# A change to a kernel

A Trainium2 kernel in Tile. Each change is traced through the code before it is run; then its result is given, and at the end why.

## The inputs

From the reference program:

~~~python
D_MODEL = 1024
BATCH = 1
SEQ = 1024
DEPTH = 1
DEC_BATCH = 8
DEC_SEQ = 1
PAST_LEN = 8192
PAGE_SIZE = 128
SB_HEADS = 8
SB_HEAD_DIM = 64
SB_WIDTH = SB_HEADS * SB_HEAD_DIM
SB_BLOCK = 128
SB_BIAS_INIT = -8.0
GLA_HEADS = 4
GLA_HEAD_K = 64
GLA_HEAD_V = 128
GLA_K_WIDTH = GLA_HEADS * GLA_HEAD_K
GLA_V_WIDTH = GLA_HEADS * GLA_HEAD_V
GLA_GATE_RANK = 16
GLA_TAU = 16.0
GLA_CHUNK = 64
D_FF = 4 * D_MODEL
ALPHA = (2.0 * DEPTH) ** 0.25
BETA = (8.0 * DEPTH) ** -0.25
LN_EPS = 1e-5
GN_EPS = 1e-6
IN_SPLITS = (SB_WIDTH, SB_WIDTH, SB_WIDTH, GLA_K_WIDTH, GLA_K_WIDTH, GLA_V_WIDTH, GLA_V_WIDTH,
             GLA_GATE_RANK, D_MODEL, D_MODEL)
N_IN = 3 * SB_WIDTH + 2 * GLA_K_WIDTH + 2 * GLA_V_WIDTH + GLA_GATE_RANK + 2 * D_MODEL
kernel_name = "stickbreak_gla_deepnorm_adaln_step"
_first_inputs = setup_inputs
_narrow_inputs = setup_inputs
~~~

The reference program's inputs, by name, type and shape:

~~~text
x_prompt: float32 [1, 1024, 1024]
x_sample: float32 [8, 1, 1024]
cache_k: float32 [1, 640, 128, 8, 64]
cache_v: float32 [1, 640, 128, 8, 64]
state_gla: float32 [1, 8, 4, 64, 128]
page_table: int32 [8, 64]
c_prompt: float32 [1, 1024]
c_sample: float32 [8, 1024]
w_ada: float32 [1, 1024, 6144]
b_ada: float32 [1, 6144]
w_in: float32 [1, 1024, 5136]
sb_bias: float32 [1, 8]
w_gla_g2: float32 [1, 16, 256]
b_gla_g: float32 [1, 256]
gla_norm_g: float32 [1, 128]
w_up_a: float32 [1, 512, 1024]
w_up_b: float32 [1, 512, 1024]
w_o: float32 [1, 1024, 1024]
ln1_g: float32 [1, 1024]
ln1_b: float32 [1, 1024]
w_ff1: float32 [1, 1024, 4096]
w_ff2: float32 [1, 4096, 1024]
ln2_g: float32 [1, 1024]
ln2_b: float32 [1, 1024]
~~~

## The kernel

This version passes the check below. Parts that the changes do not touch are left out, as marked.

~~~python
import heapq
from contextlib import ExitStack
import numpy as np
import concourse.bass as bass
import concourse.tile as tile
from concourse import mybir
from concourse._compat import with_exitstack
F32 = mybir.dt.float32
F32R = mybir.dt.float32r
I32 = mybir.dt.int32
U8 = mybir.dt.uint8
AF = mybir.ActivationFunctionType
ALU = mybir.AluOpType
AX = mybir.AxisListType
PSUM = bass.MemoryType.PSUM
P = 128
D = 1024
T = 1024
NB = 8
HS = 8
DFF = 4096
ALPHA = 2.0 ** 0.25
LN_EPS = 1e-5
GN_EPS = 1e-6
C_Q, C_K, C_V = 0, 512, 1024
C_GQ, C_GK, C_GV, C_GR, C_GL = 1536, 1792, 2048, 2560, 3072
C_BA, C_BB = 3088, 4112
ADA_LAG, SLAG = 16.0, 3.0
K_PACE, K_LAG, V_LAG = 8.5, 4.0, 9.0
A_LAG, A_PACE, B_LAG, SG_MAX = 8.0, 2.0, 3.0, 5
N_HK, N_MID, N_RAW, N_W, N_KV = 8, 10, 3, 3, 3
class Flow:
    def __init__(self):
        self.t, self.q, self.n = 0.0, [], 0
    def spawn(self, gen, lag=0.0):
        heapq.heappush(self.q, (self.t + lag, self.n, gen, None))
        self.n += 1
    def one(self):
        due, n, gen, cond = heapq.heappop(self.q)
        self.t = max(self.t, due)
        if cond is not None and not cond():
            heapq.heappush(self.q, (self.t + 0.5, n, gen, cond))
            return
        w = next(gen, "end")
        if w != "end":
            lag, cond = (0.0, w) if callable(w) else (w or 0.0, None)
            heapq.heappush(self.q, (self.t + lag, n, gen, cond))
    def due(self, budget=1.5):
        until = self.t + budget
        polled = 0
        while self.q and self.q[0][0] <= min(self.t, until) and polled < 40:
            polled += 1
            self.one()
    def run(self, streams):
        wait = [None] * len(streams)
        idle = 0
        def ready(x):
            w = wait[x]
            return w is None or (w() if callable(w) else self.t >= w)
        while streams:
            for x in range(len(streams)):
                if ready(x):
                    break
            else:
                times = [w for w in wait if w is not None and not callable(w)]
                if times and (not self.q or self.q[0][0] > min(times)):
                    self.t = max(self.t, min(times))
                    continue
                idle += 1
                assert self.q and idle < 100000, "nothing left that could go on"
                self.one()
                continue
# ... lines 73 to 78 left out
            if w == "end":
                del streams[x], wait[x]
            else:
                wait[x] = w if callable(w) else self.t + w
            self.due()
    def drain(self):
        while self.q:
            self.one()
@with_exitstack
def tile_trunk_step(ctx: ExitStack, tc: tile.TileContext, i: dict, o: dict):
    nc = tc.nc
    V, S, G, E = nc.vector, nc.scalar, nc.gpsimd, nc.tensor
    cp = ctx.enter_context(tc.tile_pool(name="cp", bufs=1))
    sb = ctx.enter_context(tc.tile_pool(name="sb", bufs=1))
    ps = ctx.enter_context(tc.tile_pool(name="ps", bufs=1, space=PSUM))
    def hk(shape, name, dt=F32):
        return sb.tile(list(shape), dt, tag="hk", name=name, bufs=N_HK)
    def mid(shape, name, dt=F32):
        return sb.tile(list(shape), dt, tag="mid", name=name, bufs=N_MID)
    def fa(shape, name, dt=F32):
        return sb.tile(list(shape), dt, tag="fa", name=name, bufs=8)
    def b1(name):
        return sb.tile([P, 512], F32R, tag="b1", name=name, bufs=16)
    def b2(name):
        return sb.tile([P, 512], F32R, tag="b2", name=name, bufs=16)
    def small(shape, name, dt=F32):
        return sb.tile(list(shape), dt, tag="small", name=name, bufs=5)
    def lns(shape, name):
        return sb.tile(list(shape), F32, tag="lns", name=name, bufs=10)
    def raw(shape, name):
        return sb.tile(list(shape), F32, tag="raw", name=name, bufs=N_RAW)
    def kvt(shape, name):
        return sb.tile(list(shape), F32, tag="kv", name=name, bufs=N_KV)
    def dk(shape, name):
        return sb.tile(list(shape), F32, tag="dk", name=name, bufs=4)
    def p_mm(shape=(P, 512), name="pmm"):
        return ps.tile(list(shape), F32, tag="mm", name=name, bufs=2)
    def p_z(shape=(P, 512), name="pz"):
        return ps.tile(list(shape), F32, tag="z", name=name, bufs=2)
    def p_big(x, shape=(P, 512), name="pbig"):
        return (p_mm, p_z)[x % 2](shape, name)
    def p_tr(shape=(P, 512), name="ptr"):
        return ps.tile(list(shape), F32, tag="tr", name=name, bufs=2)
    flow = Flow()
    def mm(out, lhsT, rhs, start, stop, **kw):
        n = 1
        for x in out.shape[1:]:
            n *= x
        passes, m = (1, 128) if lhsT.dtype == F32R else (4, max(32, out.shape[0]))
        flow.t += max(0.03, n * passes / 2400.0 * (m / 128.0 if m < 128 else 1.0))
        return E.matmul(out, lhsT, rhs, start=start, stop=stop, **kw)
    def turn(out, in_, idn):
        flow.t += 0.11
        E.transpose(out, in_, idn)
    x_p = i["x_prompt"][0]
    x_s = i["x_sample"].rearrange("b t d -> (b t) d")
    w_ada, w_in = i["w_ada"][0], i["w_in"][0]
    w_up = (i["w_up_a"][0], i["w_up_b"][0])
    w_o, w_ff1, w_ff2 = i["w_o"][0], i["w_ff1"][0], i["w_ff2"][0]
    ck = i["cache_k"].rearrange("l n (g r) h d -> (l n g) (r h d)", r=4)
    cv = i["cache_v"].rearrange("l n (g r) h d -> (l n g) (r h d)", r=4)
    st0 = i["state_gla"][0]
    y_p = o["y_prompt"][0]
    y_s = o["y_sample"].rearrange("b t d -> (b t) d")
    nk_p = o["new_k_prompt"][0, 0].rearrange("t h d -> t (h d)")
    nv_p = o["new_v_prompt"][0, 0].rearrange("t h d -> t (h d)")
    ns_p = o["new_state_prompt"][0, 0]
    nk_s = o["new_k_sample"][0].rearrange("b t h d -> (b t) (h d)")
# ... lines 147 to 156 left out
    ident = cp.tile([P, P], F32, name="ident")
    G.memset(ident, 0.0)
    G.affine_select(ident, ident, [[-1, P]], ALU.not_equal, 1.0, base=0, channel_multiplier=1)
    sel = cp.tile([P, 8], F32, name="sel")
# ... lines 161 to 164 left out
    for c in range(2):
        t = cp.tile([P, 8], F32, name=f"sel2_{c}")
        V.tensor_tensor(t, ident[:, 32 * c : 32 * c + 8], ident[:, 64 + 32 * c : 72 + 32 * c], ALU.add)
        sel2.append(t)
    ones = cp.tile([P, P], F32, name="ones")
    V.memset(ones, 1.0)
    eps_ln = cp.tile([P, 1], F32, name="eps_ln")
    V.memset(eps_ln, LN_EPS)
    eps_gn = cp.tile([P, 1], F32, name="eps_gn")
    V.memset(eps_gn, GN_EPS)
    zcol = cp.tile([P, 1], F32, name="zcol")
    V.memset(zcol, 0.0)
    tri = cp.tile([P, P], F32, name="tri")
    G.memset(tri, 1.0)
    G.affine_select(tri, tri, [[-1, P]], ALU.is_gt, 0.0, base=0, channel_multiplier=1)
    invm = cp.tile([P, P], F32, name="invm")
# ... lines 181 to 185 left out
    gmask = cp.tile([P, 4, P], U8, name="gmask")
# ... lines 187 to 194 left out
    hmask = cp.tile([P, 512], U8, name="hmask")
    V.tensor_copy(hmask, hm_f)
    nat = cp.tile([P, 512], F32, name="nat")
# ... lines 198 to 203 left out
    bias_b = cp.tile([P, HS], F32, name="bias_b")
    nc.scalar.dma_start(bias_b, i["sb_bias"][0].partition_broadcast(P))
    nbias_b = cp.tile([P, HS], F32, name="nbias_b")
    V.tensor_scalar(nbias_b, bias_b, -1.0, None, ALU.mult)
    bias_c = cp.tile([P, 2], F32, name="bias_c")
# ... lines 209 to 211 left out
    gnorm = cp.tile([P, 1], F32, name="gnorm")
    nc.scalar.dma_start(gnorm, i["gla_norm_g"].rearrange("o (p u) -> (o p) u", u=1))
    bgla = cp.tile([P, 2], F32, name="bgla")
    nc.scalar.dma_start(bgla, i["b_gla_g"].rearrange("o (c p) -> (o p) c", p=P))
    wg2 = cp.tile([P, 256], F32, name="wg2")
    for q in range(4):
        nc.scalar.dma_start(wg2[32 * q : 32 * q + 16], i["w_gla_g2"][0])
    idx = cp.tile([P, NB * 16], I32, name="idx")
# ... lines 220 to 224 left out
    pid = cp.tile([P, 1], I32, name="pid")
# ... lines 226 to 229 left out
    def ln_stats(xs, n):
        st = lns([P, 2, 6], "st")
        for h in range(2):
            V.bn_stats(st[:n, h, :], xs[h][:n])
        mv = lns([P, 2], "mv")
        V.bn_aggr(mv[:n], st[:n].rearrange("p a b -> p (a b)"))
        rs = lns([P, 1], "rs")
        S.activation(rs[:n], mv[:n, 1:2], AF.Sqrt, bias=eps_ln[:n])
        V.reciprocal(rs[:n], rs[:n])
        return mv[:n, 0:1], rs[:n]
    def normed(dst, xs, n):
        mu, rs = ln_stats(xs, n)
        for h in range(2):
            V.tensor_scalar(dst[h][:n], xs[h][:n], mu, rs, ALU.subtract, ALU.mult)
    def split(src, hi, lo, eng=None):
        S.activation(hi, src, AF.Copy)
        (eng or G).tensor_tensor(lo, src, hi.bitcast(F32), ALU.subtract)
    def load_split(src_ap, a, b, name):
        r = raw([P, a, b], name)
        nc.sync.dma_start(r, src_ap)
        h = sb.tile([P, a, b], F32R, tag="whi", name=name + "h", bufs=N_W)
        lo = sb.tile([P, a, b], F32R, tag="wlo", name=name + "l", bufs=N_W)
        split(r, h, lo)
        return r, h, lo
    def w_cols(w, c0, n):
        return w[:, c0 : c0 + n].rearrange("(k p) c -> p k c", p=P)
    cT = cp.tile([P, 8, 32], F32, name="cT")
    V.memset(cT, 0.0)
    c9 = raw([9, D], "c9")
    nc.sync.dma_start(c9[0:1], i["c_prompt"])
    nc.sync.dma_start(c9[1:9], i["c_sample"])
    S.activation(c9, c9, AF.Silu)
    pt = p_tr([P, 8, 16], "pcT")
    for k in range(8):
        turn(pt[:, k, 0:9], c9[:, P * k : P * k + P], ident[0:9, 0:9])
    V.tensor_copy(cT[:, :, 0:9], pt[:, :, 0:9])
    done = set()
    adaT = cp.tile([P, 3, 4, 4, 9], F32, name="adaT")
    VEC = {"sh1": (0, 0), "sc1": (0, 2), "gt1": (1, 0), "sh2": (1, 2), "sc2": (2, 0), "gt2": (2, 2)}
    def ada_col(vec, k):
        g, j0 = VEC[vec]
        return adaT[:, g, k % 4, j0 + k // 4, 0:1]
    def ada_smp(vec):
        g, j0 = VEC[vec]
        return adaT[:, g, :, j0 : j0 + 2, 1:9].rearrange("p c j r -> p j c r")
    ada_acc = cp.tile([P, 512], F32, name="ada_acc")
    def ada(g):
        for j in range(4):
            c0 = 2048 * g + 512 * j
            nc.scalar.dma_start(ada_acc[32 * j : 32 * j + 32], i["b_ada"][0, c0 : c0 + 512].partition_broadcast(32))
        pa = p_mm(name="pa") if g == 0 else None
        for k in range(8):
            r = kvt([P, 2048], "ra")
            nc.sync.dma_start(r, w_ada[P * k : P * k + P, 2048 * g : 2048 * g + 2048])
            if g:
                yield ADA_LAG
                pa = p_tr(name="pa")
            for j in range(4):
                mm(
                    pa[32 * j : 32 * j + 32], cT[:, k, :], r[:, 512 * j : 512 * j + 512],
                    start=g > 0 or k == 0, stop=g > 0 or k == 7,
                )
            if g or k == 7:
                V.tensor_tensor(ada_acc, ada_acc, pa, ALU.add)
            if g:
                yield ADA_LAG
        adn = ada_acc
        pt = p_tr([P, 4, P], "pada")
# ... lines 298 to 303 left out
        if g in (0, 2):
            j0 = 2 if g == 0 else 0
            V.tensor_scalar(adaT[:, g, :, j0 : j0 + 2, :], adaT[:, g, :, j0 : j0 + 2, :], 1.0, None, ALU.add)
        if g in (1, 2):
            j0 = 0 if g == 1 else 2
            for j in range(2):
                jj = j0 + j
# ... lines 311 to 315 left out
    hsT = cp.tile([P, 8, 32], F32, name="hsT")
    V.memset(hsT, 0.0)
    def transposed(xts, evac):
        for k in range(8):
            pt = p_tr([P, 4, P], "pT")
            for t in range(4):
                turn(pt[:, t, :], xts[t][k // 4][:, P * (k % 4) : P * (k % 4) + P], ident)
            evac(k, pt.rearrange("p a b -> p (a b)"))
    def sample_T(xs, scale, shift, dst):
        pt = p_tr([P, 8, 8], "psT")
        for k in range(8):
            turn(pt[:, k, :], xs[k // 4][0:8, P * (k % 4) : P * (k % 4) + P], ident[0:8, 0:8])
        t = small([P, 2, 4, 8], "tsT")
        V.tensor_tensor(t, pt.rearrange("p (j c) r -> p j c r", j=2), scale, ALU.mult)
        V.tensor_tensor(dst[:, :, 0:8].rearrange("p (j c) r -> p j c r", j=2), t, shift, ALU.add)
    xnT = []
    ada0 = ada(0)
    for n in range(2):
        xts = []
        for t in range(4):
# ... lines 336 to 338 left out
            xw = sb.tile([P, D], F32, tag=("whi", "wlo")[t % 2], name="xw", bufs=N_W)
# ... lines 340 to 344 left out
        def evac(k, p, xk=xk):
            S.activation(xk[k], p, AF.Copy)
# ... lines 347 to 354 left out
    for n in range(2):
        for k in range(8):
            t = xnT[n][k]
            V.tensor_scalar(t, t, ada_col("sc1", k), ada_col("sh1", k), ALU.mult, ALU.add)
            split(t, hhi[k][n], hlo[k][n], V if n == 0 or k % 2 else G)
    sT = cp.tile([P, 41, 8], F32, name="sT")
    def proj_T(w, c, n):
        p = p_mm()
        m = c.stop - c.start
        for k in range(8):
            mm(p[:m], w[0][:, k, c], hhi[k][n], start=k == 0, stop=False)
            mm(p[:m], w[1][:, k, c], hhi[k][n], start=False, stop=False)
            mm(p[:m], w[0][:, k, c], hlo[k][n], start=False, stop=k == 7)
            if k % 2 and k < 7:
                yield
        return p[:m]
    def smp(r, n, slot, nat=None):
# ... lines 372 to 378 left out
        def rest():
            if slot is not None:
                p2 = p_tr([P, 8], "ps2")
                mm(p2[:n, 0:8], part[:, :n], sel, start=True, stop=True)
                S.activation(sT[:n, slot, :], p2[:n, 0:8], AF.Copy)
                done.add(("sT", slot))
            if nat is not None:
                p3 = p_tr([8, P], "ps3")
                mm(p3[:, :n], sel, part[:, :n], start=True, stop=True)
                nat(p3[:, :n])
            yield 0.0
        flow.spawn(rest(), SLAG)
    def nat_proj(c0, out, scr, nat, slot=None):
        def sums(part, cc):
            p3 = p_tr([8, 256], "ps3n")
            mm(p3, sel, part, start=True, stop=True)
            V.tensor_copy(nat[:, 256 * cc : 256 * cc + 256], p3)
            if slot is not None:
                p2 = p_tr([P, 2, 8], "pgv")
                for c in range(2):
                    mm(p2[:, c, :], part[:, P * c : P * c + P], sel, start=True, stop=True)
                V.tensor_copy(sT[:, slot + 2 * cc : slot + 2 * cc + 2, :], p2)
            done.add(("nats", c0, cc))
            yield 0.0
        for cc in range(2):
            c1 = c0 + 256 * cc
            ws = []
            pn = p_tr([P, 256], "pns")
            for kk in range(2):
                r, h, lo = load_split(
                    w_in[512 * kk : 512 * kk + 512, c1 : c1 + 256].rearrange("(k p) c -> p k c", p=P), 4, 256, "wn"
                )
                for k in range(4):
                    mm(pn[32 * k : 32 * k + 32], hsT[:, 4 * kk + k, :], r[:, k, :], start=kk == 0, stop=kk == 1)
                ws.append((h, lo))
            part = hk([P, 256], "partn")
            S.activation(part, pn, AF.Copy)
            flow.spawn(sums(part, cc), SLAG)
            for t in range(8):
                n, c = t // 4, slice(P * (t % 4), P * (t % 4) + P)
                p = p_big(t, [P, 256])
                for k in range(8):
                    h, lo = ws[k // 4]
                    mm(p, hhi[k][n][:, c], h[:, k % 4, :], start=k == 0, stop=False)
                    mm(p, hhi[k][n][:, c], lo[:, k % 4, :], start=False, stop=False)
                    mm(p, hlo[k][n][:, c], h[:, k % 4, :], start=False, stop=k == 7)
                    if k == 3:
                        yield
                vt = hk([P, 256], "vnat")
                S.activation(vt, p, AF.Copy)
                if out is not None:
                    nc.scalar.dma_start(out[P * t : P * t + P, 256 * cc : 256 * cc + 256], vt)
                nc.scalar.dma_start(scr[n][cc][P * (t % 4) : P * (t % 4) + P, :], vt)
                yield
            done.add(("nat", c0, cc))
# ... lines 434 to 436 left out
        def to_q(p, c=c):
            S.activation(q_nat[:, P * c : P * c + P], p, AF.Copy)
            done.add(("q", c))
        smp(r, P, None, to_q)
    osT = cp.tile([P, 4, 32], F32, name="osT")
    V.memset(osT, 0.0)
    def gather(src, b, j, name):
        t = kvt([P, 2048], name)
        G.indirect_dma_start(t, None, src, bass.IndirectOffsetOnAxis(ap=idx[:, 16 * b + j : 16 * b + j + 1], axis=0))
        return t
    def k_task():
        yield lambda: all(("q", c) in done for c in range(4))
        for b in range(NB):
# ... lines 450 to 452 left out
            qb = ps.tile([P, 512], F32, tag="qb", name="qb", bufs=1)
# ... lines 454 to 459 left out
    def k_dot(j, z, qb, kt):
        k3 = kt.rearrange("p (r c) -> p r c", c=512)
        V.tensor_tensor(k3, k3, qb[:, None, :].to_broadcast([P, 4, 512]), ALU.mult)
        V.tensor_reduce(z[:, :, :, j], kt.rearrange("p (r h d) -> p r h d", r=4, h=8), AX.X, ALU.add)
        yield 0.0
    def k_post(b, z):
# ... lines 466 to 493 left out
        col = sb.tile([P, 1], F32, tag="col", name="ccol", bufs=2)
# ... lines 495 to 504 left out
    def v_task(b, wT):
        if b:
            yield lambda: ("v", b - 1) in done
        va = ps.tile([P, 512], F32, tag="va", name="va", bufs=1)
        V.memset(va, 0.0)
        left = [16]
        def product(j, vt):
            for r in range(4):
                mm(
                    va[32 * r : 32 * r + 8], wT[:, r, j, :], vt[:, 512 * r : 512 * r + 512],
                    start=j == 0, stop=j == 15,
                )
            left[0] -= 1
            yield 0.0
        for j in range(16):
            vt = gather(cv, b, j, "vt")
            flow.spawn(product(j, vt), V_LAG)
            yield K_PACE if b < NB - 1 else 0.6 * K_PACE
        yield lambda: left[0] == 0
        done.add(("v", b))
        vz = hk([P, 512], "vz")
        V.memset(vz, 0.0)
        V.copy_predicated(vz, hmask, va)
        yield 5.0
        po = p_tr([P, 4], "posT")
        for c in range(4):
            mm(po[:, c : c + 1], vz[:, P * c : P * c + P], ones[:, 0:1], start=True, stop=True)
        V.tensor_copy(osT[:, :, b], po)
        if b == NB - 1:
            done.add("decode")
    def attn_block(hp, h2, t, qT, kT):
        h = 2 * hp + h2
        rg = slice(64 * h2, 64 * h2 + 64)
        n = P * (t + 1)
        outs = {}
        later = None
        for s0 in range(512 * ((n - 1) // 512), -1, -512):
            w = min(512, n - s0)
            sg, kp = hk([P, 512], "sg"), hk([P, 512], "kp")
            pz = p_z()
            mm(pz[:, :w], qT[t // 4][rg, P * (t % 4) : P * (t % 4) + P], kT[s0 // 512][rg, :w], start=True, stop=True)
            S.activation(sg[:, :w], pz[:, :w], AF.Sigmoid, bias=bias_b[:, h : h + 1], scale=0.125)
            S.activation(kp[:, :w], pz[:, :w], AF.Sigmoid, bias=nbias_b[:, h : h + 1], scale=-0.125)
            if later is None:
                G.tensor_tensor(sg[:, w - P : w], sg[:, w - P : w], tri, ALU.mult)
                G.tensor_tensor(kp[:, w - P : w], kp[:, w - P : w], tri, ALU.mult)
                G.tensor_tensor(kp[:, w - P : w], kp[:, w - P : w], invm, ALU.add)
            init = 1.0 if later is None else later[:, 0:1]
            V.tensor_tensor_scan(
                kp[:, 0:w][:, ::-1], kp[:, 0:w][:, ::-1], zcol.to_broadcast([P, w]), init, ALU.mult, ALU.max
            )
            V.tensor_tensor(sg[:, 0 : w - 1], sg[:, 0 : w - 1], kp[:, 1:w], ALU.mult)
# ... lines 557 to 561 left out
    def attn_proj(hp):
# ... lines 563 to 567 left out
        for n in range(2):
            p = yield from proj_T(ws["q"][1:], slice(0, P), n)
            S.activation(qT[n], p, AF.Copy)
            yield
        def to_k(p):
            k_n = small([8, P], "k_n")
            S.activation(k_n, p, AF.Copy)
            nc.scalar.dma_start(nk_s[:, P * hp : P * hp + P], k_n)
        smp(ws["k"][0], P, None, to_k)
        for n in range(2):
            p = yield from proj_T(ws["k"][1:], slice(0, P), n)
            S.activation(kT[n], p, AF.Copy)
            yield
        def k_out():
            for n in range(2):
                pt = p_tr([P, 4, P], "pkn")
                for t in range(4):
                    turn(pt[:, t, :], kT[n][:, P * t : P * t + P], ident)
                kn = hk([P, 4, P], "kn")
                S.activation(kn, pt, AF.Copy)
                nc.scalar.dma_start(
                    nk_p[512 * n : 512 * n + 512, P * hp : P * hp + P].rearrange("(t p) c -> p t c", p=P), kn
                )
                yield 2.0
            done.add(("k_out", hp))
        flow.spawn(k_out(), 4.0)
        flow.spawn(attn_task(hp, qT, kT), 4.0)
    live = [0]
    def attn_task(hp, qT, kT):
        yield lambda: ("nat", C_V, hp // 2) in done
        vp = [mid([P, 4, P], f"vp{x}") for x in range(2)]
        for x in range(2):
            c0 = P * (hp % 2)
            nc.sync.dma_start(vp[x], d_v[x][hp // 2][:, c0 : c0 + P].rearrange("(t p) c -> p t c", p=P))
        for t in range(8):
            ob = small([P, P], "ob")
            for h2 in range(2):
                need = t // 4 + 1
                yield lambda: live[0] + need <= SG_MAX
                live[0] += need
                ats = attn_block(hp, h2, t, qT, kT)
                flow.spawn(attn_back(hp, t, h2, ats, vp, ob, need), A_LAG + 1.5 * need)
                yield A_PACE
    def attn_back(hp, t, h2, ats, vp, ob, need):
        for ent in ats.values():
            sg, _, w = ent
            pt = p_tr([P, 4, P], "paT")
            for b in range(w // P):
                turn(pt[:, b, :], sg[:, P * b : P * b + P], ident)
            at = fa([P, 4, P], "at")
            S.activation(at[:, : w // P], pt[:, : w // P], AF.Copy)
            ent[1] = at
            yield 0.4
        live[0] -= need
        yield B_LAG
        po = p_z([P, P], "po")
        rg = slice(64 * h2, 64 * h2 + 64)
        for s in range(t + 1):
            mm(
                po[rg, :], vp[s // 4][:, s % 4, rg], ats[512 * (s // 4)][1][:, s % 4, :], start=s == 0, stop=s == t,
            )
        S.activation(ob[rg], po[rg], AF.Copy)
        if ("half", hp, t) in done:
            nc.scalar.dma_start(d_o[0][hp][t // 4][:, P * (t % 4) : P * (t % 4) + P], ob)
            done.add(("attn", hp, t))
        done.add(("half", hp, t))
    def log_sig(dst, x, b, tmp):
        S.activation(tmp, x, AF.Abs, bias=b)
        S.activation(tmp, tmp, AF.Exp, scale=-1.0)
        S.activation(tmp, tmp, AF.Ln, bias=1.0)
        V.tensor_scalar(dst, x, b, 0.0, ALU.add, ALU.min)
        V.tensor_tensor(dst, dst, tmp, ALU.subtract)
    def rms_gate(o_ap, gate, dst, n):
        sq = hk([P, 512], "sq")
        S.activation(sq[:, :n], o_ap, AF.Square)
        yield 3.0
        pm = p_tr()
        mm(pm[:, :n], ones, sq[:, :n], start=True, stop=True)
        S.activation(sq[:, :n], pm[:, :n], AF.Sqrt, bias=eps_gn, scale=1.0 / P)
        V.reciprocal(sq[:, :n], sq[:, :n])
        V.tensor_tensor(sq[:, :n], sq[:, :n], o_ap, ALU.mult)
        V.scalar_tensor_tensor(dst, sq[:, :n], gnorm, gate, ALU.mult, ALU.mult)
    gmt = cp.tile([P, 4, P], F32, name="gmt")
    V.memset(gmt, 0.0)
    ogs = cp.tile([P, 4, 32], F32, name="ogs")
    V.memset(ogs, 0.0)
    SL_GQ, SL_GK, SL_GV, SL_GR, SL_GL, SL_BA, SL_BB = 12, 14, 16, 20, 24, 25, 33
    s_car = [cp.tile([P, P], F32, name=f"s_car{hp}") for hp in range(2)]
    glT = cp.tile([P, 256], F32, name="glT")
    def gla():
        rl = small([P, 8, 16], "wgl")
        nc.sync.dma_start(rl, w_cols(w_in, C_GL, 16))
        hl = small([P, 8, 16], "wglh", F32R)
        ll = small([P, 8, 16], "wgll", F32R)
        split(rl, hl, ll)
        smp(rl, 16, SL_GL)
        for n in range(2):
            p = yield from proj_T((hl, ll), slice(0, 16), n)
            for x in range(2):
                q = 2 * n + x
                S.activation(glT[32 * q : 32 * q + 16], p[:, 256 * x : 256 * x + 256], AF.Copy)
            yield
        for hp in range(2):
            V.memset(s_car[hp], 0.0)
        before = None
        for n in range(2):
            for hp in range(2):
                if before is not None:
                    yield lambda before=before: ("core",) + before in done
                before = (hp, n)
                dcy = []
                flow.spawn(gla_decay(hp, n, dcy), 3.0)
                srs = []
                for h2 in range(2):
                    wr = load_split(w_cols(w_in, C_GR + P * (2 * hp + h2), P), 8, P, "wgr")
                    if n == 0:
                        smp(wr[0], P, SL_GR + 2 * hp + h2)
                    p = yield from proj_T(wr[1:], slice(0, P), n)
                    sr = mid([P, 512], f"sr{n}")
                    S.activation(sr, p, AF.Sigmoid)
                    V.tensor_tensor(sr, sr, p, ALU.mult)
                    srs.append(sr)
                    yield
                wq = load_split(w_cols(w_in, C_GQ + P * hp, P), 8, P, "wgq")
                if n == 0:
                    smp(wq[0], P, SL_GQ + hp)
                yield lambda: len(dcy) > 0
                ki, ke, eb = dcy
                qd = fa([P, 512], "qd")
                p = yield from proj_T(wq[1:], slice(0, P), n)
                V.scalar_tensor_tensor(qd, p, 0.125, eb, ALU.mult, ALU.mult)
                yield
                wk = load_split(w_cols(w_in, C_GK + P * hp, P), 8, P, "wgk")
                if n == 0:
                    smp(wk[0], P, SL_GK + hp)
                p = yield from proj_T(wk[1:], slice(0, P), n)
                V.tensor_tensor(ki, ki, p, ALU.mult)
                V.tensor_tensor(ke, ke, p, ALU.mult)
                flow.spawn(gla_core(hp, n, qd, ki, ke, eb, srs), 4.0)
    def gla_decay(hp, n, dcy):
        b, tmp = hk([P, 512], "b"), hk([P, 512], "gtmp")
        for x in range(2):
            cs = slice(256 * x, 256 * x + 256)
            q = slice(32 * (2 * n + x), 32 * (2 * n + x) + 16)
            p = p_tr([P, 256])
            mm(p, wg2[q, P * hp : P * hp + P], glT[q], start=True, stop=True)
            log_sig(tmp[:, cs], p, bgla[:, hp : hp + 1], b[:, cs])
        for c in range(8):
            cs = slice(64 * c, 64 * c + 64)
            V.tensor_tensor_scan(b[:, cs], ones[:, 0:64], tmp[:, cs], 0.0, ALU.mult, ALU.add)
        ki, ke, eb = (fa([P, 512], x) for x in ("ki", "ke", "eb"))
        S.activation(eb, b, AF.Exp, scale=1.0 / 16)
        S.activation(ki, b, AF.Exp, scale=-1.0 / 16)
        b3 = b.rearrange("p (c x) -> p c x", x=64)
        V.tensor_tensor(
            ke.rearrange("p (c x) -> p c x", x=64), b3[:, :, 63:64].to_broadcast([P, 8, 64]), b3, ALU.subtract
        )
        S.activation(ke, ke, AF.Exp, scale=1.0 / 16)
        dcy += [ki, ke, eb]
        yield 0.0
    def gla_core(hp, n, qd, ki, ke, eb, srs):
        ken = hk([P, 4, P], "ken")
        pt = p_tr([P, 4, P], "pke")
        for t in range(4):
            turn(pt[:, t, :], ke[:, P * t : P * t + P], ident)
        S.activation(ken, pt, AF.Copy)
        gv = [mid([P, 2, 256], f"gv{x}") for x in range(2)]
        for x in range(2):
            nc.sync.dma_start(gv[x], d_gv[n][hp][256 * x : 256 * x + 256, :].rearrange("(t p) c -> p t c", p=P))
        sa = [hk([P, 4, P], f"sa{x}") for x in range(2)]
        V.tensor_copy(sa[0][:, 0, :], s_car[hp])
        yield 4.0
        for half in range(2):
            pu = p_tr([P, 4, P], "pu")
            for cc in range(4):
                c = 4 * half + cc
                t, r = c // 2, 64 * (c % 2)
                for h2 in range(2):
                    mm(
                        pu[64 * h2 : 64 * h2 + 64, cc, :], ken[r : r + 64, t, 64 * h2 : 64 * h2 + 64],
                        gv[t // 2][r : r + 64, t % 2, P * h2 : P * h2 + P], start=True, stop=True,
                    )
                nxt = sa[(c + 1) // 4][:, (c + 1) % 4, :] if c < 7 else s_car[hp]
                V.scalar_tensor_tensor(
                    nxt, sa[c // 4][:, c % 4, :], eb[:, 64 * c + 63 : 64 * c + 64], pu[:, cc, :], ALU.mult, ALU.add
                )
            yield 2.0
        if n == 1:
            nc.scalar.dma_start(ns_p[2 * hp : 2 * hp + 2].rearrange("h k v -> (h k) v"), s_car[hp])
        yield 2.0
        for h2 in range(2):
            rg = slice(64 * h2, 64 * h2 + 64)
            pa = p_tr([P, 4, P], "patt")
            for t in range(4):
                c = slice(P * t, P * t + P)
                mm(pa[:, t, :], ki[rg, c], qd[rg, c], start=True, stop=True)
            V.copy_predicated(gmt, gmask, pa)
            yield 4.0
            po = p_z([P, 512], "pgo")
            for t in range(4):
                oc = po[:, P * t : P * t + P]
                mm(
                    oc, gv[t // 2][:, t % 2, P * h2 : P * h2 + P], gmt[:, t, :], start=t == 0, stop=False,
                    skip_group_check=True,
                )
                for x in range(2):
                    ci = 2 * t + x
                    mm(
                        oc[:, 64 * x : 64 * x + 64], sa[ci // 4][rg, ci % 4, :], qd[rg, 64 * ci : 64 * ci + 64],
                        start=False, stop=t == 3 and x == 1, skip_group_check=True,
                    )
            flow.spawn(gla_out(hp, n, h2, po, srs[h2]), 3.0)
            yield 3.0
    def gla_out(hp, n, h2, po, sr):
        og = hk([P, 512], "og")
        yield from rms_gate(po, sr, og, 512)
        nc.scalar.dma_start(d_o[1][2 * hp + h2][n], og)
        if h2:
            done.add(("core", hp, n))
    def gla_sample():
        yield lambda: all(("sT", x) in done for x in range(SL_GQ, SL_BA) if not SL_GV <= x < SL_GV + 4)
        yield lambda: all(("nats", C_GV, x) in done for x in range(2))
        qT, kT2 = sT[:, SL_GQ : SL_GQ + 2, :], sT[:, SL_GK : SL_GK + 2, :]
        s0t = kvt([P, 2, 2, 4, P], "s0")
        s0 = [[s0t[:, hp, x] for x in range(2)] for hp in range(2)]
        for hp in range(2):
            for x in range(2):
                nc.sync.dma_start(
                    s0[hp][x], st0[4 * x : 4 * x + 4, 2 * hp : 2 * hp + 2].rearrange("b h k v -> (h k) b v")
                )
        gs = hk([P, 512], "gs")
        la, tm, dec_, inv, qd = (gs[:, 16 * x : 16 * x + 16].rearrange("p (a b) -> p a b", b=8) for x in range(5))
        qm, am = (
            gs[:, 96 + 32 * x : 128 + 32 * x].rearrange("p (a b c) -> p a b c", a=2, b=8) for x in range(2)
# ... lines 802 to 805 left out
        for hp in range(2):
            p = p_tr([P, 8], "plas")
            mm(p, wg2[0:16, P * hp : P * hp + P], sT[0:16, SL_GL, :], start=True, stop=True)
            log_sig(la[:, hp], p, bgla[:, hp : hp + 1], tm[:, hp])
        yield 6.0
        S.activation(dec_, la, AF.Exp, scale=1.0 / 16)
        S.activation(inv, la, AF.Exp, scale=-1.0 / 16)
        V.scalar_tensor_tensor(qd, qT, 0.125, dec_, ALU.mult, ALU.mult)
        V.tensor_tensor(inv, inv, kT2, ALU.mult)
        V.tensor_tensor(inv, inv, qd, ALU.mult)
        for dst, src in ((qm, qd), (am, inv)):
            V.memset(dst, 0.0)
            for h2 in range(2):
                rg = slice(64 * h2, 64 * h2 + 64)
                V.tensor_copy(dst[rg, :, :, h2], src[rg])
        yield 5.0
        pa = p_tr([P, 32], "patts")
        mm(pa, ones, am.rearrange("p a b c -> p (a b c)"), start=True, stop=True)
        pi = p_z([P, 32], "pinter")
        for hp in range(2):
            for b in range(8):
                mm(pi[:, 16 * hp + 2 * b : 16 * hp + 2 * b + 2], s0[hp][b // 4][:, b % 4, :], qm[:, hp, b, :], start=True, stop=True)
        gvT = sT[:, SL_GV : SL_GV + 4, :].rearrange("p (a c) b -> p a c b", a=2)
        V.tensor_tensor(ot, pa.rearrange("p (a b c) -> p a c b", a=2, b=8), gvT, ALU.mult)
# ... lines 830 to 838 left out
        for hp in range(2):
            for b in range(8):
                pv = p_tr([P, P], "pvb")
                for h2 in range(2):
                    h = 2 * hp + h2
                    mm(
                        pv[64 * h2 : 64 * h2 + 64], ident[32:40, 32 + b : 33 + b].to_broadcast([8, 64]),
                        gv_nat[:, P * h : P * h + P], start=True, stop=True,
                    )
                V.tensor_scalar(s0[hp][b // 4][:, b % 4, :], s0[hp][b // 4][:, b % 4, :], dec_[:, hp, b : b + 1], None, ALU.mult)
                V.scalar_tensor_tensor(
                    s0[hp][b // 4][:, b % 4, :], pv, kT2[:, hp, b : b + 1], s0[hp][b // 4][:, b % 4, :], ALU.mult, ALU.add
                )
                yield 1.5
            for x in range(2):
                nc.scalar.dma_start(
                    ns_s[4 * x : 4 * x + 4, 2 * hp : 2 * hp + 2].rearrange("b h k v -> (h k) b v"), s0[hp][x]
                )
            yield 3.0
    def branch_gates():
        blocks = [(x, m) for x in range(2) for m in range(8)]
        while blocks:
            some = blocks[: 3 if len(blocks) == 3 else 1]
            del blocks[: len(some)]
            ws = []
            for n in range(2):
                for y, (x, m) in enumerate(some):
                    if n == 0:
                        ws.append(load_split(w_cols(w_in, (C_BA, C_BB)[x] + P * m, P), 8, P, "wbr"))
                        smp(ws[y][0], P, (SL_BA, SL_BB)[x] + m)
                    p = yield from proj_T(ws[y][1:], slice(0, P), n)
                    g = hk([P, 512], "brg")
                    S.activation(g, p, AF.Sigmoid)
                    nc.scalar.dma_start(d_br[x][m][n], g)
                    yield 0.0
                if not blocks:
                    done.add(("gates", n))
    def sample_gates():
        yield lambda: all(("sT", SL_BA + m) in done for m in range(16))
        S.activation(sT[:, SL_BA : SL_BA + 16, :], sT[:, SL_BA : SL_BA + 16, :], AF.Sigmoid)
        done.add("gates_s")
    def rows(vec, alloc=hk):
        out = []
        for h in range(2):
            t = alloc([P, 512], "row")
            nc.sync.dma_start(t, vec[512 * h : 512 * h + 512].partition_broadcast(P))
            out.append(t)
        return out
    def sub_ln(xs, n, g_t, b_t):
        normed(xs, xs, n)
        for h in range(2):
            G.tensor_tensor(xs[h][:n], xs[h][:n], g_t[h][:n], ALU.mult)
            G.tensor_tensor(xs[h][:n], xs[h][:n], b_t[h][:n], ALU.add)
    def halves(dram, n, name, alloc=hk):
        out = []
        for h in range(2):
            t = alloc([n, 512], name)
            nc.sync.dma_start(t, dram[:, 512 * h : 512 * h + 512])
            out.append(t)
        return out
    def sample_rows(*drams):
        t = kvt([8, 4, 512], "srow")
        for x, dram in enumerate(drams):
            nc.sync.dma_start(t[:, 2 * x : 2 * x + 2, :], dram.rearrange("b (h c) -> b h c", h=2))
        return [[t[:, 2 * x + h, :] for h in range(2)] for x in range(2)]
    def store(dram, xs, n):
        for h in range(2):
            nc.scalar.dma_start(dram[:, 512 * h : 512 * h + 512], xs[h][:n])
    ms, h2s = hsT, cT
    def mix_up(n, mh):
        yield lambda: all(("attn", hp, 4 * n + t) in done for hp in range(4) for t in range(4))
        yield lambda: ("core", 0, n) in done and ("core", 1, n) in done and ("gates", n) in done
        ohl = []
        for x in range(2):
            for k in range(4):
                r = hk([P, 512], "or")
                nc.sync.dma_start(r, d_o[x][k][n])
                h, lo = b1("oh"), b1("ol")
# ... lines 917 to 919 left out
        for m in range(8):
            acc = []
            r = raw([P, 2, 4, P], "ru")
            wh = sb.tile([P, 2, 4, P], F32R, tag="whi", name="wuh", bufs=N_W)
            wl = sb.tile([P, 2, 4, P], F32R, tag="wlo", name="wul", bufs=N_W)
# ... lines 925 to 945 left out
    def wo_tiles(cc):
        ws = []
        for kk in range(2):
            ws.append(load_split(
                w_o[512 * kk : 512 * kk + 512, 256 * cc : 256 * cc + 256].rearrange("(k p) c -> p k c", p=P),
                4, 256, "wo",
            ))
        return ws
    def mix_out(n, mh):
        yield lambda: "ada1" in done and "ada2" in done and ("core", 1, 1) in done
        yield lambda: all(("attn", hp, 7) in done for hp in range(4))
        yield 3.0
        gt_t, g_t, b_t = rows(d_gate[0][0], fa), rows(i["ln1_g"][0], fa), rows(i["ln1_b"][0], fa)
        xr = [halves(x_p[512 * n + P * t : 512 * n + P * t + P], P, "xr", mid) for t in range(4)]
        for cc in range(4):
            cs = slice(256 * (cc % 2), 256 * (cc % 2) + 256)
            hf = cc // 2
            ws = wo_tiles(cc)
            for t in range(4):
                c = slice(P * t, P * t + P)
                p = p_big(t, [P, 256])
                for k in range(8):
# ... lines 968 to 982 left out
    def mix_sample():
        V.memset(h2s, 0.0)
        got = []
        def up_sum(x, m0, part):
            p2 = p_tr([P, 2, 8], "pups2")
            for c in range(2):
                mm(p2[:, c, :], part[:, P * c : P * c + P], sel, start=True, stop=True)
            sl = (SL_BA, SL_BB)[x] + m0
            V.tensor_tensor(sT[:, sl : sl + 2, :], sT[:, sl : sl + 2, :], p2, ALU.mult)
            got.append(0)
            yield 0.0
        for x in (1, 0):
            if x == 0:
                yield lambda: "decode" in done
            for m0 in range(0, 8, 2):
                r = raw([P, 4, 256], "rus")
# ... lines 999 to 1002 left out
                for k in range(4):
                    mm(pp[32 * k : 32 * k + 32], src[:, k, :], r[:, k, :], start=True, stop=True)
                part = hk([P, 256], "partu")
                S.activation(part, pp, AF.Copy)
                flow.spawn(up_sum(x, m0, part), SLAG)
        yield lambda: len(got) == 8
        V.tensor_tensor(ms[:, :, 0:8], sT[:, SL_BA : SL_BA + 8, :], sT[:, SL_BB : SL_BB + 8, :], ALU.add)
        xs, gts = sample_rows(x_s, d_gate[0][1:9])
        def out_sum(cc, part):
            cs = slice(256 * (cc % 2), 256 * (cc % 2) + 256)
            hf = cc // 2
            p3 = p_tr([8, 256], "pos2")
            mm(p3, sel, part, start=True, stop=True)
            V.tensor_tensor(gts[hf][:, cs], gts[hf][:, cs], p3, ALU.mult)
            V.scalar_tensor_tensor(xs[hf][:, cs], xs[hf][:, cs], ALPHA, gts[hf][:, cs], ALU.mult, ALU.add)
            got.append(0)
            yield 0.0
        for cc in range(4):
# ... lines 1021 to 1065 left out
    def ffn(n, h2, smpl):
        NU = DFF // P
        f = [[fa([P, 512], f"f{t}{h}") for h in range(2)] for t in range(4)]
        yield lambda: ("h2", n) in done and (not smpl or "h2s" in done)
        yield 4.0
        pfs = ps.tile([P, 512], F32, tag="va", name="pfs", bufs=1) if smpl else None
        hid = {}
        def up_smp(u, part):
            p2 = p_tr([P, 8], "pfs2")
            mm(p2, part, sel, start=True, stop=True)
            hs = sb.tile([P, 40], F32, tag="hs", name="hs", bufs=6)
            V.memset(hs, 0.0)
            V.tensor_scalar(hs[:, 32:40], p2, 0.0, None, ALU.max)
            V.tensor_tensor(hs[:, 0:8], hs[:, 32:40], p2, ALU.mult)
            hid[u][2] = hs
            yield 0.0
        def up(u):
            r, wh, wl = load_split(w_cols(w_ff1, P * u, P), 8, P, "wf")
            hid[u] = [None, None, None]
            if smpl:
# ... lines 1086 to 1091 left out
                S.activation(part, pp, AF.Copy)
                flow.spawn(up_smp(u, part), SLAG)
            p = p_mm()
            for k in range(8):
# ... lines 1096 to 1098 left out
                mm(p, wh[:, k, :], lo, start=False, stop=k == 7)
                if k % 2 and k < 7:
                    yield
            rl = hk([P, 512], "rl")
# ... lines 1103 to 1107 left out
        def load_down(us):
            ws = []
            wide = []
            for x, u in enumerate(us):
# ... lines 1112 to 1114 left out
                else:
                    if not wide:
                        for nm in ("wwh", "wwl"):
                            wide.append(sb.tile([P, 2, 2, 512], F32R, tag="kv", name=nm, bufs=N_KV))
# ... lines 1119 to 1122 left out
                if smpl:
                    yield lambda: hid[u][2] is not None
                    for cc in range(2):
                        q = 32 * (2 * (u % 2) + cc)
                        mm(pfs[q : q + 32], hid[u][2][:, 0:32], r[:, cc, :], start=u < 2, stop=u >= NU - 2)
            return ws
        def down_tile(us, ws, t, cc):
            tk = slice(P * t, P * t + P)
            p = (p_z, p_tr)[cc]()
            for x, u in enumerate(us):
                h, lo, _ = hid[u]
                wh, wl = ws[x]
                mm(p, h[:, tk], wh[:, cc, :], start=x == 0, stop=False)
                mm(p, h[:, tk], wl[:, cc, :], start=False, stop=False)
                mm(p, lo[:, tk], wh[:, cc, :], start=False, stop=x == len(us) - 1)
            return p
        groups = [list(range(u, u + 2)) for u in range(0, NU, 2)]
# ... lines 1140 to 1143 left out
        for x, us in enumerate(groups[:-1]):
# ... lines 1145 to 1147 left out
            for t in range(4):
                for cc in range(2):
                    p = down_tile(us, ws, t, cc)
                    if x == 0:
                        V.tensor_copy(f[t][cc], p)
                    else:
                        V.tensor_tensor(f[t][cc], f[t][cc], p, ALU.add)
                    yield
# ... lines 1156 to 1165 left out
        if smpl:
# ... lines 1167 to 1170 left out
            for cc in range(2):
                p3 = p_tr([8, 512], "pfs3")
                mm(p3, sel2[cc], part, start=True, stop=True)
                V.tensor_tensor(gts[cc], gts[cc], p3, ALU.mult)
                V.scalar_tensor_tensor(xs[cc], xs[cc], ALPHA, gts[cc], ALU.mult, ALU.add)
# ... lines 1176 to 1195 left out
    h2a, h2b = [], []
    def main():
        yield from nat_proj(C_V, nv_p, d_v, v_nat)
        for hp in range(4):
            if hp:
                yield lambda: ("attn", hp - 1, 7) in done and ("k_out", hp - 1) in done
            yield from attn_proj(hp)
        mha, mhb = [], []
        yield from mix_up(0, mha)
        yield from mix_out(0, mha)
        yield from mix_up(1, mhb)
        flow.spawn(second_in(0, h2a, b1))
        yield from mix_out(1, mhb)
        flow.spawn(second_in(1, h2b, b2), 60.0)
        yield from ffn(0, h2a, False)
        yield from ffn(1, h2b, True)
    def second():
        yield from nat_proj(C_GV, None, d_gv, gv_nat, SL_GV)
        yield from gla()
    def v_smp():
        yield lambda: all(("nats", C_V, cc) in done for cc in range(2))
        nc.scalar.dma_start(nv_s, v_nat)
    def conditioning():
        for g in (1, 2):
            yield from ada(g)
    def samples():
        yield from gla_sample()
        yield lambda: ("core", 1, 1) in done and "gates_s" in done
        yield from mix_sample()
    flow.spawn(k_task())
    flow.spawn(conditioning(), 20.0)
    flow.spawn(sample_gates(), 50.0)
    flow.spawn(samples(), 100.0)
    flow.spawn(v_smp(), 20.0)
    flow.run([main(), second(), branch_gates()])
    flow.drain()
    print("flow", flow.t)
_INS = [
    "x_prompt", "x_sample", "cache_k", "cache_v", "state_gla", "page_table", "c_prompt", "c_sample",
# ... lines 1235 to 1237 left out
_OUTS = [
# ... lines 1239 to 1247 left out
def _build(arrays):
    import concourse.bacc as _bacc
    nc = _bacc.Bacc("TRN2", target_bir_lowering=False, num_devices=1)
    ins = {
        n: nc.dram_tensor(f"in_{n}", a.shape, mybir.dt.from_np(a.dtype), kind="ExternalInput").ap()
        for n, a in arrays.items()
    }
    outs = {n: nc.dram_tensor(f"out_{n}", s, F32, kind="ExternalOutput").ap() for n, s in _OUTS}
    with tile.TileContext(nc) as tc:
        with tc.manual_schedule(engines={mybir.EngineType.PE}):
            tile_trunk_step(tc, ins, outs)
    return nc
def kernel(**inputs):
    from concourse.bass_utils import run_bass_kernel_spmd as _run
    arrays = {n: np.ascontiguousarray(inputs[n]) for n in _INS}
    nc = _build(arrays)
    r = _run(nc, [{f"in_{n}": a for n, a in arrays.items()}], core_ids=[0])
    return tuple(r.results[0][f"out_{n}"] for n, _ in _OUTS)
~~~

## The check

Each version is built for the chip and then run in the instruction-level simulator with its race detector on. The run must end, and the outputs must be finite and agree with the reference within bounds. A version can fail by a data race, a semaphore race, a deadlock, NaN or inf, wrong values, a read of memory that it has not written, or a refusal by the build. The simulator fills memory that was never written with NaN and refuses most reads of bytes that still belong to an earlier tile. Tile gives a tile its slot at its first write; tiles of one tag take their slots in the order in which the code first writes them, while other ready work may be reordered; a deadlock over slots is found when the kernel is built.

## Change 1, to the kernel above

~~~diff
--- before.py
+++ after.py
@@ -25,13 +25,14 @@
 C_Q, C_K, C_V = 0, 512, 1024
 C_GQ, C_GK, C_GV, C_GR, C_GL = 1536, 1792, 2048, 2560, 3072
 C_BA, C_BB = 3088, 4112
-ADA_LAG, SLAG = 16.0, 3.0
+ADA_LAG, SLAG, G_LAG = 16.0, 3.0, 6.0
 K_PACE, K_LAG, V_LAG = 8.5, 4.0, 9.0
 A_LAG, A_PACE, B_LAG, SG_MAX = 8.0, 2.0, 3.0, 5
-N_HK, N_MID, N_RAW, N_W, N_KV = 8, 10, 3, 3, 3
+N_HK, N_MID, N_RAW, N_W, N_KV = 10, 8, 3, 3, 3
+GATES_EARLY = 5
 class Flow:
     def __init__(self):
-        self.t, self.q, self.n = 0.0, [], 0
+        self.t, self.q, self.n, self.busy = 0.0, [], 0, 0.0
     def spawn(self, gen, lag=0.0):
         heapq.heappush(self.q, (self.t + lag, self.n, gen, None))
         self.n += 1
@@ -125,7 +126,9 @@
         for x in out.shape[1:]:
             n *= x
         passes, m = (1, 128) if lhsT.dtype == F32R else (4, max(32, out.shape[0]))
-        flow.t += max(0.03, n * passes / 2400.0 * (m / 128.0 if m < 128 else 1.0))
+        dt = max(0.03, n * passes / 2400.0 * (m / 128.0 if m < 128 else 1.0))
+        flow.t += dt
+        flow.busy += dt
         return E.matmul(out, lhsT, rhs, start=start, stop=stop, **kw)
     def turn(out, in_, idn):
         flow.t += 0.11
@@ -263,7 +266,12 @@
     for k in range(8):
         turn(pt[:, k, 0:9], c9[:, P * k : P * k + P], ident[0:9, 0:9])
     V.tensor_copy(cT[:, :, 0:9], pt[:, :, 0:9])
-    done = set()
+    class Log(set):
+        def add(self, x):
+            set.add(self, x)
+            if x == "gla" or x[0] in ("core", "kd", "v", "gates", "h2") or (x[0] == "attn" and x[2] in (3, 7)):
+                print("at %.0f busy %.0f" % (flow.t, flow.busy), x)
+    done = Log()
     adaT = cp.tile([P, 3, 4, 4, 9], F32, name="adaT")
     VEC = {"sh1": (0, 0), "sc1": (0, 2), "gt1": (1, 0), "sh2": (1, 2), "sc2": (2, 0), "gt2": (2, 2)}
     def ada_col(vec, k):
@@ -655,6 +663,7 @@
     s_car = [cp.tile([P, P], F32, name=f"s_car{hp}") for hp in range(2)]
     glT = cp.tile([P, 256], F32, name="glT")
     def gla():
+        done.add("gla")
         rl = small([P, 8, 16], "wgl")
         nc.sync.dma_start(rl, w_cols(w_in, C_GL, 16))
         hl = small([P, 8, 16], "wglh", F32R)
@@ -703,7 +712,7 @@
                 p = yield from proj_T(wk[1:], slice(0, P), n)
                 V.tensor_tensor(ki, ki, p, ALU.mult)
                 V.tensor_tensor(ke, ke, p, ALU.mult)
-                flow.spawn(gla_core(hp, n, qd, ki, ke, eb, srs), 4.0)
+                flow.spawn(gla_core(hp, n, qd, ki, ke, eb, srs), G_LAG)
     def gla_decay(hp, n, dcy):
         b, tmp = hk([P, 512], "b"), hk([P, 512], "gtmp")
         for x in range(2):
@@ -736,25 +745,25 @@
             nc.sync.dma_start(gv[x], d_gv[n][hp][256 * x : 256 * x + 256, :].rearrange("(t p) c -> p t c", p=P))
         sa = [hk([P, 4, P], f"sa{x}") for x in range(2)]
         V.tensor_copy(sa[0][:, 0, :], s_car[hp])
-        yield 4.0
-        for half in range(2):
-            pu = p_tr([P, 4, P], "pu")
-            for cc in range(4):
-                c = 4 * half + cc
-                t, r = c // 2, 64 * (c % 2)
+        yield G_LAG
+        pu = [p_tr([P, 4, P], f"pu{x}") for x in range(2)]
+        for x in range(2):
+            r = slice(64 * x, 64 * x + 64)
+            for t in range(4):
                 for h2 in range(2):
                     mm(
-                        pu[64 * h2 : 64 * h2 + 64, cc, :], ken[r : r + 64, t, 64 * h2 : 64 * h2 + 64],
-                        gv[t // 2][r : r + 64, t % 2, P * h2 : P * h2 + P], start=True, stop=True,
+                        pu[x][64 * h2 : 64 * h2 + 64, t, :], ken[r, t, 64 * h2 : 64 * h2 + 64],
+                        gv[t // 2][r, t % 2, P * h2 : P * h2 + P], start=True, stop=True,
                     )
-                nxt = sa[(c + 1) // 4][:, (c + 1) % 4, :] if c < 7 else s_car[hp]
-                V.scalar_tensor_tensor(
-                    nxt, sa[c // 4][:, c % 4, :], eb[:, 64 * c + 63 : 64 * c + 64], pu[:, cc, :], ALU.mult, ALU.add
-                )
-            yield 2.0
+        for c in range(8):
+            nxt = sa[(c + 1) // 4][:, (c + 1) % 4, :] if c < 7 else s_car[hp]
+            V.scalar_tensor_tensor(
+                nxt, sa[c // 4][:, c % 4, :], eb[:, 64 * c + 63 : 64 * c + 64], pu[c % 2][:, c // 2, :],
+                ALU.mult, ALU.add,
+            )
+        yield G_LAG
         if n == 1:
             nc.scalar.dma_start(ns_p[2 * hp : 2 * hp + 2].rearrange("h k v -> (h k) v"), s_car[hp])
-        yield 2.0
         for h2 in range(2):
             rg = slice(64 * h2, 64 * h2 + 64)
             pa = p_tr([P, 4, P], "patt")
@@ -762,7 +771,7 @@
                 c = slice(P * t, P * t + P)
                 mm(pa[:, t, :], ki[rg, c], qd[rg, c], start=True, stop=True)
             V.copy_predicated(gmt, gmask, pa)
-            yield 4.0
+            yield G_LAG
             po = p_z([P, 512], "pgo")
             for t in range(4):
                 oc = po[:, P * t : P * t + P]
@@ -776,7 +785,7 @@
                         oc[:, 64 * x : 64 * x + 64], sa[ci // 4][rg, ci % 4, :], qd[rg, 64 * ci : 64 * ci + 64],
                         start=False, stop=t == 3 and x == 1, skip_group_check=True,
                     )
-            flow.spawn(gla_out(hp, n, h2, po, srs[h2]), 3.0)
+            flow.spawn(gla_out(hp, n, h2, po, srs[h2]), 2.0)
             yield 3.0
     def gla_out(hp, n, h2, po, sr):
         og = hk([P, 512], "og")
@@ -858,6 +867,7 @@
     def branch_gates():
         blocks = [(x, m) for x in range(2) for m in range(8)]
         while blocks:
+            yield lambda: len(blocks) > 16 - GATES_EARLY or "gla" in done
             some = blocks[: 3 if len(blocks) == 3 else 1]
             del blocks[: len(some)]
             ws = []
@@ -1211,6 +1221,7 @@
         yield from ffn(1, h2b, True)
     def second():
         yield from nat_proj(C_GV, None, d_gv, gv_nat, SL_GV)
+        yield lambda: ("attn", 3, 7) in done and ("k_out", 3) in done
         yield from gla()
     def v_smp():
         yield lambda: all(("nats", C_V, cc) in done for cc in range(2))
~~~

### Trace

1. Hunks in order.
- Constants: `G_LAG` 6.0 is new. `hk` slots go 8→10, `mid` slots 10→8. `GATES_EARLY = 5`.
- `Flow.busy`, `mm`, `Log`: build-time bookkeeping and printing only.
- `gla`: adds `"gla"` to `done`; `gla_core` is spawned at lag 6.
- `gla_core`: two `pu` tiles of PSUM tag `tr` (bufs 2) are live together; all 16 matmuls precede the 8 scan steps; lags change.
- `gla_out` lag 3→2: PSUM tags `z` and `tr`.
- `branch_gates`: stops after 5 blocks until `"gla"`.
- `second`: `gla()` starts only after `("attn", 3, 7)` and `("k_out", 3)`.

2. `Log.add`. For strings, `x[0]` is one character ("d" of "decode", "a" of "ada1"), and no string added begins with "v", so no `x[0]` test matches. `x[2]` is read only for `("attn", hp, t)`, which has three members. No exception arises.

3. Space. `hk` and `mid` tiles are both at most 2 KiB per partition (`[P,512]`, `[P,4,P]`, `[P,2,256]` fp32). +2 and −2 slots leave SBUF unchanged. PSUM stays mm 2 + z 2 + tr 2 + qb 1 + va 1 = 8 banks.

4. `pu` indices. The old code gave chunk c the values `t = c // 2`, `r = 64*(c % 2)`. The new `pu[x][:, t, :]` uses rows `64x`, and the scan reads `pu[c % 2][:, c // 2, :]`. c=0 reads pu0 block 0; c=5 reads pu1 block 2, rows 64–127 of token tile 2; c=7 reads pu1 block 3 and writes `s_car[hp]`. The mapping matches. Each matmul has `start=True, stop=True`; the Trainium skill's "PSUM — Partial Sum Buffer" states that a first matmul clears bits and not data, so earlier blocks survive. Each row tile now owns its bank, which is what that page asks of different row tiles.

5. Two `tr` slots at once. `pu0` and `pu1` take both. Their readers are emitted in the same step, with no yield between. Does any other task hold a `tr` tile across a yield? In `nat_proj`, `pn` is read before the first yield; `ada` takes `pa` after `yield ADA_LAG` and reads it before the next; `attn_back`, `rms_gate` and `v_task` read theirs at once. No printed holder blocks `pu1`.

6. `ns_p` store. It follows the scan in code, reads `s_car[hp]` after c=7 writes it, and Tile orders that pair.

7. Flow gates. `branch_gates`: `len(blocks) > 11` holds for 16, 15, 14, 13, 12, giving 5 blocks, then it waits for "gla". Attention needs no gate block. `main` enters `mix_up(0)`, which waits on `("core", ·, 0)` and `("gates", 0)`; both follow once `gla` starts. `gla_sample` and `sample_gates` wait holding no tile. No cycle in the Python scheduler. Part of `run` is left out.

8. `mid` with 8 slots, attention phase. `gla` no longer overlaps it. `attn_task` takes 2 `vp` tiles; `qT` and `kT` are allocated in lines left out, at most 4 tiles of this size. Head pair `hp` starts only after `("attn", hp-1, 7)`, so the peak is 6.

9. `mid`, gla phase. Each core holds `srs` (2) and `gv` (2). The line `yield lambda before=before: ("core",) + before in done` keeps the next iteration back until `gla_out` with `h2=1` has emitted its read of `sr`. Peak 4, with attention tiles already read out.

10. `mid`, `mix_out`. `xr` is 4 × 2 = 8 tiles, exactly `N_MID`. `mix_out` first waits for `("core", 1, 1)` and all attention, so every earlier `mid` tile has had its last reader emitted. For `mix_out(1)`, the 8 new loads need the 8 old slots, and `second_in(0, ...)` is spawned between the two calls. If it read the old `xr` tiles, 16 tiles would have been in play against 10 slots in the passing code too. Its body and the end of `mix_out` are left out, so any further `mid` use there cannot be counted. The printed count fits with no margin.

11. `fa` (8). A core holds `ki, ke, eb, qd` = 4. `at` tiles belong to attention, now finished. `mix_out` takes 6 after the last core. Pressure is lower than before.

12. `hk` (10). A core holds `ken, sa0, sa1`, then `og, sq` per head: at worst 7. `brg` is released by its store. `vz` in `v_task` is held across `yield 5.0`: 8. `gs` in `gla_sample` is held over many yields: 9. `b, tmp` of `gla_decay` precede the core's tiles and are read in their own step. `k_post` is left out. `mix_up(0)` may overlap the n=1 cores; its `r` tiles are loaded for the split, in lines partly left out.

13. `z` (2). `po` is written, then held until `rms_gate` reads `o_ap` after `yield 3.0`, about 5 time units. For h2=0: spawn at T, `sq` at T+2, last read at T+5. The core resumes at T+3, emits `pa`, yields 6, and writes the second `po` at T+9. One `po` is live at a time. `attn_block`, the heavy `z` user, no longer overlaps. `pi` in `gla_sample` may overlap; its reader lies in lines left out. It runs after the GK slots are done, which is during the hp=1, n=0 iteration, as before. `p_big` in `mix_out` starts after the last core.

14. `mm` (2) and weight tags (3). `proj_T` holds one bank across yields. After "gla", the streams using `mm` are `gla`, `branch_gates` and later `mix_up`, `mix_out` and `ffn`. `mix_up(0)` needs `("gates", 0)`, set only in the final group of three (11 blocks remain: 8 singles, then 3), so at most the last n=1 projections overlap. That final group holds all 3 `whi`/`wlo` slots across yields. Could `gla` need a fourth then? `run` picks the first ready stream, so `second` outranks `branch_gates`, which advances while `gla` waits for cores. A `load_split` of `gla` emitted inside the final group would wait for a slot freed only by n=1 matmuls emitted later on the PE queue, whose order is manual, behind `gla`'s own matmuls. That would be a build-time deadlock. It requires 8 single blocks, each 48 matmuls of 512 columns, about 10 time units, to finish before the last `wgk` load. A core's wait spans roughly 6+6+6+6+3+6+5 ≈ 38 units, or about 4 blocks. Three such waits precede the last iteration, giving room for about 11 blocks. So the final group can begin before iteration (1,1) loads its weights.

15. Test of step 14. Bare yields inside `proj_T` are handled by lines 73–78 of `run`, which are left out, so whether a stream can be displaced mid-block is not shown. The explicit `yield 0.0` after each projection does allow a switch. Eight singles take about 82 units plus interleaved work; the three waits total about 114, less the time spent in core, decode and sample matmuls. The final group, 6 projections of 5 units each at n=0 and n=1 (about 30 units), would then fall inside the third wait, near its end. If the core finishes before the group's n=1 pass, `gla` loads `wgr` while all three slots are held.

16. Weighing. Values, operands and space close in steps 3–6. Tile supplies all semaphores, and in step 4 each row tile of `pu` owns its bank, so races are unlikely. Two slot risks remain: `mid` at exactly 8, and the weight tags in steps 14–15. The second follows from printed lines and the time estimate places the final group across the end of the third wait. A slot deadlock at build is the likeliest outcome, though the timing is approximate.

Verdict before the run: it deadlocks (chance of passing: 42 in 100).

### Result

The version passed the check.

## Why change 1 passed

A near version failed with a data race:

~~~text
PsumBankConflict: PSUM bank conflict (core 0): PE WRITE(pu_6267) and the earlier PE WRITE(pu_6267) both use PSUM bank 0, partitions 0-31, and nothing orders them: the earlier instruction is PE instruction #2953 and engine PE is only synchronized with PE instructions through #2920. PSUM collision: two Tensor Engine matmuls from different row tiles (stationary operands at SBUF partitions 0 and 64, tiling mode 64x64) write the same PSUM bank quadrant (partitions 0-63 and 0-63) without ordering. The PE array runs different row tiles of one tiling mode concurrently; on trn2 this is NRT error 1004 (PSUM_COLLISION) at 4 or more fp32 columns per matmul and silently wrong sums at 1-2 columns.
[cut]
~~~

From that version to this one (the hunks that bear on the fault; 3 others are left out):

~~~diff
--- before.py
+++ after.py
@@ -740,21 +747,20 @@
         V.tensor_copy(sa[0][:, 0, :], s_car[hp])
         yield G_LAG
-        for half in range(2):
-            pu = p_tr([P, 4, P], "pu")
-            for cc in range(4):
-                c = 4 * half + cc
-                t, r = c // 2, 64 * (c % 2)
+        pu = [p_tr([P, 4, P], f"pu{x}") for x in range(2)]
+        for x in range(2):
+            r = slice(64 * x, 64 * x + 64)
+            for t in range(4):
                 for h2 in range(2):
                     mm(
-                        pu[64 * h2 : 64 * h2 + 64, cc, :], ken[r : r + 64, t, 64 * h2 : 64 * h2 + 64],
-                        gv[t // 2][r : r + 64, t % 2, P * h2 : P * h2 + P], start=True, stop=True,
+                        pu[x][64 * h2 : 64 * h2 + 64, t, :], ken[r, t, 64 * h2 : 64 * h2 + 64],
+                        gv[t // 2][r, t % 2, P * h2 : P * h2 + P], start=True, stop=True,
                     )
-            for cc in range(4):
-                c = 4 * half + cc
-                nxt = sa[(c + 1) // 4][:, (c + 1) % 4, :] if c < 7 else s_car[hp]
-                V.scalar_tensor_tensor(
-                    nxt, sa[c // 4][:, c % 4, :], eb[:, 64 * c + 63 : 64 * c + 64], pu[:, cc, :], ALU.mult, ALU.add
-                )
-            yield G_LAG
+        for c in range(8):
+            nxt = sa[(c + 1) // 4][:, (c + 1) % 4, :] if c < 7 else s_car[hp]
+            V.scalar_tensor_tensor(
+                nxt, sa[c // 4][:, c % 4, :], eb[:, 64 * c + 63 : 64 * c + 64], pu[c % 2][:, c // 2, :],
+                ALU.mult, ALU.add,
+            )
+        yield G_LAG
         if n == 1:
             nc.scalar.dma_start(ns_p[2 * hp : 2 * hp + 2].rearrange("h k v -> (h k) v"), s_car[hp])
~~~

The fragile place is the `pu` matmuls in `gla_core`. Even chunks take their stationary operand `ken` from partitions 0–63 and odd chunks from 64–127, which are two row tiles. The Trainium skill's "PSUM — Partial Sum Buffer" states that different row tiles must not write one bank at the same time and that software has to order them. The message gives the same rule and the same error 1004.

The near version issued rows 0 and 64 back to back into one `pu = p_tr([P, 4, P], "pu")`. The message names operands at partitions 0 and 64, both writing partitions 0–63. That is likely two `h2 = 0` matmuls of an even and an odd chunk.

The earlier passing kernel had the same matmuls in one tile. There a `V.scalar_tensor_tensor` read `pu[:, cc, :]` after each chunk, so the next write to that bank waited on a reader that had itself waited on the earlier write. The near version moved those reads after the matmuls and lost that order.

This version keeps it right with `pu = [p_tr([P, 4, P], f"pu{x}") for x in range(2)]` and `r = slice(64 * x, 64 * x + 64)`: each row tile has its own live tile and bank. The scan reads `pu[c % 2][:, c // 2, :]`, the same chunks. The chip was not run.

The trace in hindsight. Step 4 closed the real risk. Step 15 went wrong: "If the core finishes before the group's n=1 pass, `gla` loads `wgr` while all three slots are held." Step 14 says the same of any `load_split` of `gla` "emitted inside the final group". Both assumed that the final group holds three slots from its start. In `branch_gates`, `load_split` sits inside `for y, (x, m) in enumerate(some)`, so each load precedes its own projection. All three slots are taken only from the third load to the end of the first n=1 projection, about 10 units.

On the trace's own numbers, 82 units of singles plus two projections put that window at about 92–102 of the 114 units of waiting. The group ends near 113. Step 15 was also wrong to take the core's own matmul time off those waits, because `one` adds the lag after `next(gen, "end")` returns. Step 16's "across the end of the third wait" would on these numbers describe the group's tail, when a slot is free again. This stays an estimate: step 15 subtracts decode and sample matmuls without a figure, and lines 73–78 of `run` are not shown.

The three-block group also stood in the earlier passing kernel. It stands in this version too, and the build found no deadlock.

To carry over. When a change moves the PSUM readers out from between matmuls of one tiling mode whose stationary operands start at different partitions and which write the same PSUM bank quadrant, check that each row tile writes its own PSUM tile or that something still orders the writes. Before forecasting a slot deadlock from timing, mark the exact first write and last read between which all slots are held.
